# A change to a kernel

A Trainium2 kernel in Tile. Each change is traced through the code before it is run; then its result is given, and at the end why.

## The inputs

From the reference program:

~~~python
D_MODEL = 1024
BATCH = 1
SEQ = 512
DEPTH = 2
HEAD_DIM = 64
N_HEADS_A = D_MODEL // (2 * HEAD_DIM)
N_HEADS_B = D_MODEL // (2 * HEAD_DIM)
N_KV_B = N_HEADS_B // 4
N_HEADS_C = D_MODEL // HEAD_DIM
WINDOW_B = 128
DILATION_PAIRS = ((128, 1), (512, 4), (2048, 16))
BLOCK = 128
D_FF = 4 * D_MODEL
EPS = 1e-6
EVEN_IN_WIDTH = 3 * N_HEADS_A * HEAD_DIM + N_HEADS_B * HEAD_DIM + 2 * N_KV_B * HEAD_DIM
EVEN_MIX_WIDTH = (N_HEADS_A + N_HEADS_B) * HEAD_DIM
ODD_IN_WIDTH = 3 * N_HEADS_C * HEAD_DIM + N_HEADS_C
ODD_MIX_WIDTH = N_HEADS_C * HEAD_DIM
kernel_name = "hybrid_dilated_swa_sink_fox_sqrelu"
_drawn_inputs = setup_inputs
def setup_inputs(seed: int = 0) -> dict:
    key = jax.random.key(seed)
    ks = jax.random.split(key, 18)
    n_even = (DEPTH + 1) // 2
    n_odd = DEPTH // 2
    d = D_MODEL
    def nrm(k, shape, fan_in):
        return jax.random.normal(k, shape, jnp.float32) * fan_in ** -0.5
    def gain(k, shape):
        return 1.0 + 0.02 * jax.random.normal(k, shape, jnp.float32)
    return {
        "x": jax.random.normal(ks[0], (BATCH, SEQ, d), jnp.float32),
        "g_mix": gain(ks[1], (DEPTH, d)),
        "g_mlp": gain(ks[2], (DEPTH, d)),
        "w_in_even": nrm(ks[3], (n_even, d, EVEN_IN_WIDTH), d),
        "a_q_gain": gain(ks[4], (n_even, HEAD_DIM)),
        "a_k_gain": gain(ks[5], (n_even, HEAD_DIM)),
        "b_q_gain": gain(ks[6], (n_even, HEAD_DIM)),
        "b_k_gain": gain(ks[7], (n_even, HEAD_DIM)),
        "b_sinks": 0.5 * jax.random.normal(ks[8], (n_even, N_HEADS_B), jnp.float32),
        "w_out_even": nrm(ks[9], (n_even, EVEN_MIX_WIDTH, d), EVEN_MIX_WIDTH),
        "w_in_odd": nrm(ks[10], (n_odd, d, ODD_IN_WIDTH), d),
        "b_forget": jax.random.uniform(ks[11], (n_odd, N_HEADS_C), jnp.float32, 2.0, 6.0),
        "c_q_gain": gain(ks[12], (n_odd, HEAD_DIM)),
        "c_k_gain": gain(ks[13], (n_odd, HEAD_DIM)),
        "w_out_odd": nrm(ks[14], (n_odd, ODD_MIX_WIDTH, d), ODD_MIX_WIDTH),
        "w_up": nrm(ks[15], (DEPTH, d, D_FF), d),
        "w_down": nrm(ks[16], (DEPTH, D_FF, d), D_FF),
    }
def setup_inputs(seed=0):
    import zlib
    import numpy as np
    out = dict(_drawn_inputs(seed))
    spreads = {}
    factors = {'g_mix': 4.632,
     'a_q_gain': 8.0,
     'a_k_gain': 8.0,
     'b_q_gain': 8.0,
     'b_k_gain': 8.0,
     'c_q_gain': 8.0,
     'c_k_gain': 8.0,
     'b_sinks': 64.0}
    for name, (base, spread) in spreads.items():
        noise = np.random.default_rng([zlib.crc32(name.encode()), seed]).standard_normal(out[name].shape)
        drawn = base * np.exp(spread * noise) if base else spread * noise
        out[name] = __import__('jax').numpy.asarray(drawn.astype(out[name].dtype))
    for name, factor in factors.items():
        out[name] = (out[name] * factor).astype(out[name].dtype)
    return out
~~~

## The kernel

This version passes the check below. Parts that the changes do not touch are left out, as marked.

~~~python
# ... lines 1 to 4 stand in the diff
from concourse import mybir
from concourse.masks import make_identity
F32 = mybir.dt.float32
F32R = mybir.dt.float32r
BF16 = mybir.dt.bfloat16
I32 = mybir.dt.int32
AF = mybir.ActivationFunctionType
OP = mybir.AluOpType
AX = mybir.AxisListType
PSUM = bass.MemoryType.PSUM
P = 128
S = 512
D = 1024
DC = D // P
NT = S // P
FF = 4096
HD = 64
EPS = 1e-6
BIG = 1e30
HA = 8
HC = 16
RAW = 4
NHI = 7
NLO = 7
PAT_OP = (('pool', 'pool'), ('pool', 'dve'), ('pool', 'dve'), ('act', 'pool'))
SQ = (4, 4, 5, 5, 6, 6, 7, 7, 10)
R = 6
PAT_START = (('act', 'dve'), ('act', 'dve'))
WARM = 24
# ... lines 34 to 39 stand in the diff
XL = ((0, 0, 256), (0, 256, 512), (1, 0, 512), (1, 0, 0))
SQP = 5
SENG_W = 'vvvv'
FIN15 = (0, 0, 1, 3, 5)
REST = 11
UNP = True
LD1 = 6
PRE0 = 3
LS = 2
FIN = (0, 0, 1, 1, 2)
FIND = (0, 3, 7, 12, 17)
SCALE = (12, 14, 16, 18)
FIN12 = (0, 5)
RPL = 22
SC3 = (1, 3, 5, 7)
STATS = 3
# ... lines 56 to 62 stand in the diff
YLO = 'dve'
SSQ = "vector"
def trunk(ctx, tc, x, g_mix, g_mlp, w_in_even, a_q_gain, a_k_gain, b_q_gain, b_k_gain, b_sinks,
          w_out_even, w_in_odd, b_forget, c_q_gain, c_k_gain, w_out_odd, w_up, w_down, out):
    nc = tc.nc
    slopes = (2.0 ** (-8.0 * np.arange(1, 17) / 16)).astype(np.float32)
    consts = ctx.enter_context(tc.tile_pool(name="consts", bufs=1))
    small = ctx.enter_context(tc.tile_pool(name="small", bufs=2))
    act = ctx.enter_context(tc.tile_pool(name="act", bufs=14))
    wp = ctx.enter_context(tc.tile_pool(name="wp", bufs=3))
    ps = ctx.enter_context(tc.tile_pool(name="ps", bufs=1, space=PSUM))
    dram = ctx.enter_context(tc.tile_pool(name="dram", bufs=1, space=bass.MemoryType.DRAM))
    def bank(tag, name):
        return ps.tile([P, 512], F32, tag=tag, bufs=BANKS[tag], name=name)
    def slot(name):
        return act.tile([P, 2, 512], F32R, tag="act", name=name)
    def acc_slot(name):
        return act.tile([P, 2, 512], F32, tag="acc", bufs=4, name=name)
    ident = consts.tile([P, P], F32, name="ident")
    make_identity(nc, ident)
    identb = consts.tile([P, P], BF16, name="identb")
    nc.vector.tensor_copy(identb, ident)
    ones = consts.tile([P, P], F32, name="ones")
    nc.vector.memset(ones, 1.0)
    warm = consts.tile([P, 1], F32, name="warm")
    nc.scalar.activation(warm, ones[:, :1], AF.Exp)
    gcol = consts.tile([P, 40], F32, name="gcol")
    gg = consts.tile([P, 3], F32, name="gg")
    nsink = consts.tile([P, HA], F32, name="nsink")
    bfor = consts.tile([P, HC], F32, name="bfor")
    maskb = consts.tile([P, P], BF16, name="maskb")
    nc.gpsimd.memset(maskb, 0.0)
    nc.gpsimd.affine_select(out=maskb, in_=maskb, pattern=[[-1, P]], compare_op=OP.is_ge, fill=-BIG,
                            base=0, channel_multiplier=1)
    xsp = dram.tile([DC // 2, P, 2, 512], F32, name="xsp")
# ... lines 98 to 103 stand in the diff
        y, t1 = (small.tile([P, NT * 8], F32, tag=f"rsq{i}", name="rsq")[:, :NT * n]
                 .rearrange("p (t h) -> p t h", h=n) for i in range(2))
        b = small.tile([P, NT * 8], I32, tag="rsqb", name="rsqb")[:, :NT * n].rearrange("p (t h) -> p t h", h=n)
        nc.vector.tensor_scalar(b, v.bitcast(I32), 1, None, op0=OP.logical_shift_right)
        nc.vector.tensor_scalar(y.bitcast(I32), b, -1.0, float(0x5f3759df), op0=OP.mult, op1=OP.add)
        for k in range(3):
            nc.vector.scalar_tensor_tensor(t1, v, -0.5, y, op0=OP.mult, op1=OP.mult)
            nc.vector.tensor_mul(t1, t1, y)
            nc.vector.scalar_tensor_tensor(dst if k == 2 else y, t1, 1.5, y, op0=OP.add, op1=OP.mult)
    def col_stats(ms):
        v = small.tile([P, NT], F32, tag="msv", name="msv")
        nc.vector.tensor_scalar(v, ms, 1.0 / D, EPS, op0=OP.mult, op1=OP.add)
        nc.vector.tensor_scalar_mul(ecol, v, EPS)
        rsqrt_small(rcol.unsqueeze(2), v.unsqueeze(2))
    def in_order(m):
        if cnt["start"]:
            tc.keep_in_program_order(m)
    def split(dst_h, dst_l, src, eng, lo="dve"):
        if eng == "act":
            in_order(nc.scalar.copy(dst_h, src))
        elif eng == "pool":
            nc.gpsimd.tensor_scalar(dst_h, src, 1.0, 1.0, op0=OP.mult, op1=OP.mult)
        else:
            nc.vector.tensor_copy(dst_h, src)
        in_order((nc.gpsimd if lo == "pool" else nc.vector).tensor_sub(dst_l, src, dst_h.bitcast(F32)))
    def scale_split(dst_h, dst_l, src, g):
        in_order(nc.scalar.activation(dst_h, src, AF.Copy, scale=g))
        in_order(nc.vector.scalar_tensor_tensor(dst_l, src, g, dst_h.bitcast(F32), op0=OP.mult, op1=OP.subtract))
    def mm3(o, wh, wl, xh, xl, start, stop, pin=False, more=False):
        m = nc.tensor.matmul(o, wh, xh, start=start, stop=False, skip_group_check=more)
        if pin:
            tc.keep_in_program_order(m)
        nc.tensor.matmul(o, wl, xh, start=False, stop=False, skip_group_check=more)
        nc.tensor.matmul(o, wh, xl, start=False, stop=stop, skip_group_check=more)
# ... lines 138 to 144 left out
        raw = wp.tile([P, kw, w], F32, tag="wraw", bufs=RAW, name="wraw")
# ... lines 146 to 155 left out
    def layer_attention(li, hT, w_in, w_out, stats=None):
        with ExitStack() as c2:
            ap = c2.enter_context(tc.tile_pool(name=f"att{li}", bufs=1, reuse_waits="tile"))
            if li == 0:
                dist = ap.tile([P, 512], mybir.dt.float16, tag="dist", name="dist")
                lt = ap.tile([P, 512], F32, tag="lt", name="lt")
                lb = ap.tile([P, 256], BF16, tag="lb", name="lb")
            vset = [ap.tile([P, NT, 4, P], F32R, tag=f"v{i}", name=f"v{i}") for i in range(2)]
            p3 = ap.tile([P, 2, 512], F32R, tag="PT3", name="PT3")
            nc.gpsimd.memset(p3[:, :, 256:384].bitcast(F32), 0.0)
            def project(cols, use, pat=PAT_ATT, ahead=False):
                n = sum(b - a for a, b in cols)
                outs = [bank("pA", f"pj{t}") for t in range(NT)]
                pairs = 0
                kw = 4 if n == 256 else 2
                w = 1024 // kw if n <= 512 and n in (256, 512) else n
                for k0 in range(0, DC, kw):
                    srcs, o = [], 0
                    for a, b in cols:
                        srcs.append((0, o, w_in[k0 * P:(k0 + kw) * P, a:b]))
                        o += b - a
                    ws = load_w(srcs, w, kw, pat)
                    if ahead:
                        yield 0
                    last = k0 + kw == DC
                    for m in range(NT if last else kw):
                        for k, t in ([(k0 + kk, m) for kk in range(kw)] if last else [(k0 + m, t) for t in range(NT)]):
                            kk = k - k0
                            o = outs[t][:, :n]
                            ts = slice(t * P, (t + 1) * P)
                            xh, xl = hT[k][:, 0, ts], hT[k][:, 1, ts]
                            hi, lo = ws[kk]
                            nc.tensor.matmul(o, xh, hi[:, :n], start=k == 0, stop=False)
                            nc.tensor.matmul(o, xh, lo[:, :n], start=False, stop=False)
                            nc.tensor.matmul(o, xl, hi[:, :n], start=False, stop=k == DC - 1)
                            pairs += 1
                            if pairs % GRAIN == 0:
                                yield GRAIN / 32 * n
                use(outs)
                yield 0
            def norm_heads(outs, nh, sq_tag="sq", sq_bufs=1 + li):
                w = nh * HD
# ... lines 198 to 216 stand in the diff
                for t in range(NT):
                    nc.tensor.transpose(pt[:, t * P:(t + 1) * P], qk[t // 2][:, t % 2, off:off + P], ident)
                return pt
            def prep_q(qk, off):
                pt = head_T(qk, off)
                both = act.tile([P, 2, 512], F32R, tag="acc", bufs=4, name="qs")
                nc.scalar.copy(both[:, 0], pt)
                nc.vector.tensor_sub(both[:, 1], pt, both[:, 0].bitcast(F32))
                q = ap.tile([P, 2, 512], F32R, tag="Q", bufs=2, name="Q")
                for h in range(2):
                    r = slice(h * HD, (h + 1) * HD)
                    r2 = slice((1 - h) * HD, (2 - h) * HD)
                    nc.sync.dma_start(q[r, h].bitcast(F32), both[r, 0].bitcast(F32))
                    nc.sync.dma_start(q[r2, h].bitcast(F32), both[r, 1].bitcast(F32))
                return q
            def prep_k(qk, off, g):
                pt = head_T(qk, off)
                both = act.tile([P, 2, 512], F32R, tag="acc", bufs=4, name="ks")
                scale_split(both[:, 0], both[:, 1], pt, g)
                ks = []
                for h in range(2):
                    k = ap.tile([P, 2, 512], F32R, tag="K", bufs=3, name="K")
                    r = slice(h * HD, (h + 1) * HD)
                    for r2 in (r, slice((1 - h) * HD, (2 - h) * HD)):
                        nc.sync.dma_start(k[r2].bitcast(F32), both[r].bitcast(F32))
                    ks.append(k)
                return ks
            def prep_v(outs, off, nh, i):
                V = vset[i % 2]
                for t in range(NT):
                    src = outs[t][:, off:off + nh * HD].rearrange("p (h d) -> p h d", d=HD)
                    scale_split(V[:, t, :nh, :HD], V[:, t, :nh, HD:], src, rcol[:, t:t + 1])
                return V
            def scores(q, k, j, kind, h, pr):
                bias = ap.tile([P, 512], F32, tag="bias", bufs=2, name="bias")
                if kind == "a":
                    nc.vector.scalar_tensor_tensor(bias, dist, -8.0 * float(slopes[HA + h]), lt, op0=OP.mult, op1=OP.add)
                elif kind == "b":
                    nc.vector.scalar_tensor_tensor(bias[:, :256], dist[:, 256:], -8.0 * float(slopes[h]), lb,
                                                   op0=OP.mult, op1=OP.add)
                else:
                    nc.sync.dma_start(bias, csp[h:h + 1, :].to_broadcast([P, S]))
                negm = small.tile([P, NT], F32, tag="negm", name="negm")
                den = small.tile([P, NT], F32, tag="den", name="den")
                rden = small.tile([P, NT], F32, tag="rden", name="rden")
                ps_ = []
                for i in range(NT):
                    qs = q[:, j, i * P:(i + 1) * P]
                    s = bank("pB", "S")
                    if kind == "b":
                        k0 = max(i - 1, 0) * P
                        n, nv = 256, (P if i == 0 else 256)
                    else:
                        k0 = 0
                        nv = (i + 1) * P
                        n = max(nv, 256)
                    nc.tensor.matmul(s[:, :n], qs, k[:, 0, k0:k0 + n], start=True, stop=False)
                    nc.tensor.matmul(s[:, :n], qs, k[:, 1, k0:k0 + n], start=False, stop=kind != "c")
# ... lines 275 to 277 left out
                    elif kind == "a":
# ... lines 279 to 281 left out
                    p = ap.tile([P, (i + 1) * P + (4 if i < 2 else 0)], F32, tag=f"P{i}", bufs=2, name="P")
# ... lines 283 to 286 left out
                    nc.vector.tensor_tensor_reduce(
                        out=p[:, :nv], in0=s[:, :nv], in1=b, op0=OP.add, op1=OP.min, scale=-0.125,
# ... lines 289 to 291 left out
                    pr.append(p)
                    ps_.append(p[:, :nv])
                    if i >= 2:
                        i0 = 0 if i == 2 else 3
                        nc.vector.reciprocal(rden[:, i0:i + 1], den[:, i0:i + 1])
                        for n in range(i0, i + 1):
                            if PSC[n] == "a":
                                nc.scalar.activation(ps_[n], ps_[n], AF.Copy, scale=rden[:, n:n + 1])
                            else:
                                nc.gpsimd.tensor_scalar(ps_[n], ps_[n], rden[:, n:n + 1], 1.0, op0=OP.mult, op1=OP.mult)
                    yield
            def values(pr, kind, V, vs, yf, j):
                pts = []
                for c in range(NT):
                    pt = bank("pB", "PT")
                    blocks = [i for i in range(c, NT) if kind != "b" or i <= c + 1]
                    n = len(blocks) * P
                    for i in blocks:
                        kb = c - (max(i - 1, 0) if kind == "b" else 0)
                        nc.tensor.transpose(pt[:, (i - c) * P:(i - c + 1) * P],
                                            pr[i][:, kb * P:(kb + 1) * P], ident)
# ... lines 313 to 316 left out
                    elif c == 2:
# ... lines 318 to 322 left out
                    nc.scalar.copy(dst[:, 0], pt[:, :n])
                    nc.vector.tensor_sub(dst[:, 1], pt[:, :n], dst[:, 0].bitcast(F32))
                    pts.append((rhs, cols))
                    yield
                po = bank("pB", "O")
                for n_, c in enumerate((0, 2, 1, 3) if kind == "b" else (0, 1, 2, 3)):
                    rhs, cols = pts[c]
                    for part in range(2):
                        nc.tensor.matmul(po[:, cols], V[:, c, vs], rhs[:, part], start=n_ == 0 and part == 0,
                                         stop=n_ == 3 and part == 1, skip_group_check=True)
                r = slice(j * HD, (j + 1) * HD)
                nc.scalar.copy(yf[r], po[HD:])
                nc.vector.tensor_add(yf[r], po[:HD], yf[r])
                yield
            ys = [None] * 8
            def head_values(prev):
                if prev is None:
                    return
                pr, kind, V, vs, yf, j, n = prev
                yield from values(pr, kind, V, vs, yf, j)
                if j:
                    y = slot(f"y{li}_{n}")
                    ys[n] = y
                    split(y[:, 0], y[:, 1], yf, "act", YLO)
            last_head = [None]
            pair = []
            def attend(get, koff, V, vslot, kind, h0, np_, y0, then=None):
                for p_ in range(np_):
                    q, kk = pair.pop(0) if pair else get(p_)
                    yf = ap.tile([P, 512], F32, tag="yf", bufs=1, name="yf")
                    yield
                    for j in range(2):
                        h = h0 + 2 * p_ + j
                        pr = []
                        old = head_values(last_head[0])
# ... lines 358 to 366 stand in the diff
                            yield
                        last_head[0] = (pr, kind, V(), vslot(2 * p_ + j), yf, j, y0 + p_)
            def last_values():
                for _ in head_values(last_head[0]):
                    yield
                last_head[0] = None
            def chain(*gens):
                for g in gens:
                    yield from g
            def run(att, dense, points):
                a = d = 0
# ... lines 378 to 389 stand in the diff
                if dense is not None:
                    for _ in dense:
                        pass
            accs = []
            def out_weights(pairs, c0):
                np_ = len(pairs)
                w = 1024 // np_
                runs, k = [], 0
                while k < np_:
                    m = k
                    while m + 1 < np_ and pairs[m + 1] == pairs[m] + 1:
                        m += 1
                    runs.append((k, 0, w_out[pairs[k] * P:(pairs[m] + 1) * P, c0 * P:c0 * P + w]))
                    k = m + 1
                return load_w(runs, w, np_, PAT_OP)
            def out_part(pairs, first, finish=None, tiles=None):
# ... lines 406 to 411 stand in the diff
                        tiles[c0] = out_weights(pairs, c0)
                    ws = tiles[c0]
                    cw = slice(e * P, (e + 1) * P)
                    if first and c % 2 == 0:
                        xl = wp.tile([P, 2, 512], F32, tag="wraw", bufs=RAW, name="xl")
                        nc.sync.dma_start(xl, xsp[c // 2])
                        accs.append(acc_slot(f"acc{li}_{c // 2}"))
                    o = bank("pA", "op")
                    for kk, n in enumerate(pairs):
                        mm3(o, ws[kk][0][:, cw], ws[kk][1][:, cw], ys[n][:, 0], ys[n][:, 1], kk == 0, kk == np_ - 1)
                    a = accs[c // 2][:, c % 2]
# ... lines 423 to 429 stand in the diff
                def use(outs):
                    st["v", g] = prep_v(outs, 0, 4, i)
                return use
            def qk_use(key, nh, *sq):
                def use(outs):
                    st["qk", key] = norm_heads(outs, nh, *sq)
                return use
            def all_of(gen):
                for _ in gen:
                    pass
            if li == 0:
                def qk_a(g):
                    return project([(g * 256, g * 256 + 256), (512 + g * 256, 512 + g * 256 + 256)], qk_use(g, 8),
                                   *((PAT_START, True) if g == 0 else ()))
                def v_a(g):
                    return project([(1024 + g * 256, 1024 + g * 256 + 256)], v_use(g, 0), PAT_START if g == 0 else PAT_ATT)
                def get_a(g, p_):
                    qk = st["qk", g]
                    return prep_q(qk, p_ * P), prep_k(qk, 256 + p_ * P, gg[:, 0:1])
                def att_a(g, then=None):
                    return attend(lambda p_: get_a(g, p_), 256, lambda: st["v", g], lambda j: j, "a", 4 * g, 2, 2 * g, then)
                def kv_b():
                    def use(outs):
                        st["v", 3] = prep_v(outs, P, 2, 1)
                        st["k", "b"] = norm_heads(outs, 2)
                    return project([(2048, 2304)], use, PAT_START)
                def get_b(p_):
                    if p_ == 0:
                        st["kb"] = prep_k(st["k", "b"], 0, gg[:, 1:2])
                    k = st["kb"][p_ // 2]
                    return prep_q(st["qk", "b"], p_ * P), [k, k]
                def att_b(then):
                    return attend(get_b, 0, lambda: st["v", 3], lambda j: j // 4, "b", 0, 4, 4, then)
                tables, first, qk0 = make_tables(ap, dist, lt, lb), start(ap, hT), qk_a(0)
                next(tables)
                for i, n in enumerate((1, 1 + 8 // GRAIN, 1 + 8 // GRAIN, 1 + 8 // GRAIN)):
                    cnt["start"] = i < STARTPIN
                    next(first)
                    for _ in range(n):
                        next(qk0)
                    if i == 0:
                        next(tables)
                cnt["start"] = False
                for _ in range(8 // GRAIN):
                    next(qk0)
                next(first)
                all_of(qk0)
                all_of(v_a(0))
# ... lines 478 to 484 stand in the diff
                    return project([(g * 256, g * 256 + 256), (1024 + g * 256, 1024 + g * 256 + 256)], qk_use(g, 8))
                def v_c(g):
                    return project([(2048 + g * 256, 2048 + g * 256 + 256)], v_use(g, g))
                def vf_c():
                    def use(outs):
                        forget(ap, outs)
                        v_use(0, 0)(outs)
                    return project([(2048, 2304), (3072, 3088)], use, PAT_START)
                def get_c(g, p_):
                    qk = st["qk", g]
                    return prep_q(qk, p_ * P), prep_k(qk, 256 + p_ * P, gg[:, 2:3])
                def att_c(g):
                    return attend(lambda p_: get_c(g, p_), 256, lambda: st["v", g], lambda j: j, "c", 4 * g, 2, 2 * g,
                                  (("qk", g + 1), lambda p_: get_c(g + 1, p_)) if g < 3 else None)
                g = vf_c()
                for _ in range(STATS):
                    next(g)
                stats()
                all_of(g)
                all_of(qk_c(0))
# ... lines 505 to 511 stand in the diff
            return accs, finish
    def squares(c, a, ssum, pool, on_pool=0):
        if c == 0:
            nc.scalar.activation(ssum, a, AF.Square)
        else:
            sq = pool.tile([P, 512], F32, tag="b", bufs=2, name="sqx")
            nc.scalar.activation(sq, a, AF.Square)
            (nc.gpsimd if c < on_pool else nc.vector).tensor_add(ssum, ssum, sq)
    def token_sums(ssum, pin=False):
        pc = bank("pB", "pc")
        for t in range(NT):
            m = nc.tensor.matmul(pc[:, t:t + 1], ssum[:, t * P:(t + 1) * P], ones[:, :1], start=True, stop=True)
            if pin:
                tc.keep_in_program_order(m)
        return pc[:, :NT]
    def start(ap, hT):
        xt = [acc_slot(f"x{i}") for i in range(4)]
        def load_x(half, a, b):
            for i in range(2):
                nc.sync.dma_start(xt[2 * half + i][:, :, a:b],
                                  x[0, i * 256:(i + 1) * 256, half * 512 + a:half * 512 + b]
                                  .rearrange("(t p) d -> p t d", p=P))
        def gains(rows, n, o):
            pg = bank("pA", "pg")
            nc.tensor.transpose(pg[:, :n], rows[:n, :], ident[:n, :n])
            in_order(nc.vector.tensor_copy(gcol[:, o:o + n], pg[:, :n]))
        def chunk(c):
            pt = bank("pB", "xT")
            for t in range(NT):
                m = nc.tensor.transpose(pt[:, t * P:(t + 1) * P],
                                        xt[c // 4 * 2 + t // 2][:, t % 2, (c % 4) * P:(c % 4 + 1) * P], ident)
                if PEPIN:
                    in_order(m)
            h = slot(f"h0_{c}")
            scale_split(h[:, 0], h[:, 1], pt, gcol[:, c:c + 1])
            hT.append(h)
            def spill():
                if c % 2 == 0:
                    xs.append(ap.tile([P, 2, 512], F32, tag="qk", bufs=4, name="xs"))
                nc.scalar.copy(xs[-1][:, c % 2], pt)
# ... lines 552 to 555 left out
        for _ in range(WARM):
            nc.tensor.matmul(w[:, :P], identb, identb, start=True, stop=True)
        xs, todo = [], []
        ms = small.tile([P, 2, NT], F32, tag="ms0", name="ms0")
        rows = ap.tile([P, P], F32, tag="P0", bufs=2, name="rows")
        nc.sync.dma_start(rows[:16], g_mix.rearrange("l (c p) -> (l c) p", p=P))
        for pair, (half, a, b) in enumerate(XL):
            if b:
                load_x(half, a, b)
            if pair == 0:
                gains(rows, 16, 0)
            for c in (2 * pair, 2 * pair + 1):
                todo.append(chunk(c))
            yield
# ... lines 570 to 572 left out
            if pair % 2:
                half = pair // 2
                for t in range(NT):
                    junk = ap.tile([P, 512], F32, tag="sq", bufs=1, name="junk")
                    m = nc.scalar.activation(junk, xt[2 * half + t // 2][:, t % 2], AF.Square,
# ... lines 578 to 582 left out
        for i, g in enumerate((a_q_gain, a_k_gain, b_q_gain, b_k_gain, c_q_gain, c_k_gain)):
            nc.sync.dma_start(rows[16 + i:17 + i, :].rearrange("o (r d) -> o r d", r=2),
                                bass.AP(tensor=g.tensor, offset=g.offset, ap=[[HD, 1], [0, 2], [1, HD]]))
        sink = small.tile([P, HA], F32, tag="sink", name="sink")
        nc.sync.dma_start(sink, bass.AP(tensor=b_sinks.tensor, offset=b_sinks.offset, ap=[[0, P], [1, HA]]))
        nc.gpsimd.tensor_scalar(nsink, sink, -1.0, 1.0, op0=OP.mult, op1=OP.mult)
# ... lines 589 to 592 left out
        nc.vector.tensor_mul(gg, gcol[:, 32:38:2], gcol[:, 33:38:2])
        yield
    def make_tables(ap, dist, lt, lb):
# ... lines 596 to 603 left out
        in_order(nc.vector.tensor_scalar(lt, dist, 128.0, None, op0=OP.is_le))
        for m in (3, 15):
            in_order(nc.vector.tensor_scalar(mi, di, m, None, op0=OP.bitwise_and))
            in_order(nc.vector.tensor_scalar(f, mi, 0.0, None, op0=OP.is_equal))
            in_order(nc.vector.tensor_add(lt, lt, f))
        in_order(nc.vector.tensor_scalar(f, dist, 0.0, None, op0=OP.is_ge))
        in_order(nc.vector.tensor_mul(lt, lt, f))
        yield
        in_order(nc.vector.tensor_scalar(f, lt, 0.0, -8.0 * BIG, op0=OP.is_equal, op1=OP.mult))
        for n in (2, 3):
            in_order(nc.vector.tensor_scalar(mf, lt, float(n), float(8 * np.log(n)), op0=OP.is_equal, op1=OP.mult))
            in_order(nc.vector.tensor_add(f, f, mf))
        in_order(nc.vector.tensor_copy(lt, f))
        in_order(nc.vector.tensor_scalar(f[:, :256], dist[:, 256:], 0.0, -8.0 * BIG, op0=OP.is_lt, op1=OP.mult))
        in_order(nc.vector.tensor_scalar(lb, dist[:, 256:], 128.0, -8.0 * BIG, op0=OP.is_ge, op1=OP.mult))
        in_order(nc.vector.tensor_add(lb, lb, f[:, :256]))
        yield
    def forget(ap, outs):
        z = ap.tile([P, NT, HC], F32, tag="fz", name="fz")
        for t in range(NT):
            nc.vector.scalar_tensor_tensor(z[:, t], outs[t][:, 256:256 + HC], rcol[:, t:t + 1], bfor,
                                           op0=OP.mult, op1=OP.add)
        pz = bank("pB", "pz")
        for t in range(NT):
# ... lines 628 to 633 left out
        nc.vector.scalar_tensor_tensor(lf, pz[:HC], 0.0, e, op0=OP.min, op1=OP.subtract)
        nc.vector.tensor_scalar_mul(lf, lf, -8.0)
        one = ap.tile([HC, S], F32, tag="sq", bufs=2, name="one")
        nc.vector.memset(one, 1.0)
        cc = ap.tile([HC, S], F32, tag="yf", bufs=1, name="cc")
        nc.vector.tensor_tensor_scan(cc, one, lf, 0.0, op0=OP.mult, op1=OP.add)
        nc.scalar.dma_start(csp, cc)
    def mlp(li, accs, attention_end, last):
        with ExitStack() as c2:
            mp = c2.enter_context(tc.tile_pool(name=f"mlp{li}", bufs=1, reuse_waits="tile"))
# ... lines 644 to 656 left out
            def halves(dst_h, dst_l, src):
                sca(nc.scalar.copy(dst_h, src))
                late.append(lambda: vec(nc.vector.tensor_sub(dst_l, src, dst_h.bitcast(F32))))
# ... lines 660 to 664 left out
            def finish(c, a):
                scale_split(xin[:, 0, c], xin[:, 1, c], a, gcol[:, 16 + 8 * li + c:17 + 8 * li + c])
# ... lines 667 to 677 left out
            def mean_squares():
                if last:
                    vec(nc.vector.tensor_scalar(r2col, token_sums(ssum, True), 1.0 / D, EPS, op0=OP.mult, op1=OP.add))
# ... lines 681 to 684 left out
                vec(nc.vector.tensor_scalar(ssum, pr, 1.0 / D, EPS, op0=OP.mult, op1=OP.add))
# ... lines 686 to 690 left out
            def scale_residual(dp, eng="gg"):
                for e in range(2):
                    scale(accs[dp][:, e], eng[e])
            r2col = small.tile([P, NT], F32, tag="r2col", name="r2col")
            items = [("U", u) for u in range(4)]
            for g in range(4):
                if g < 3:
                    items.append(("U", 4 * g + 4))
                if last:
                    items.append(("T", g))
# ... lines 701 to 705 left out
            for j, it in enumerate(items):
                first.append(len(pos))
                pos += [(j, p) for p in range({"D": 7, "T": 28}.get(it[0], 4))]
            NP = len(pos)
            raws, sums, ready, res, store = {}, {}, {}, {}, {}
            wd = w_down[li].rearrange("(u e p) c -> e p u c", e=2, p=P)
            def load(j):
# ... lines 713 to 715 left out
                raws[j] = [wp.tile([P, 4, 256], F32, tag="wraw", bufs=RAW, name="wraw") for _ in range(2)]
                for h in range(2):
                    if it[0] != "U":
                        src = wd[h, :, 4 * it[1]:4 * it[1] + 4, it[2] * 256:it[2] * 256 + 256]
                    else:
                        src = w_up[li, h * 512:(h + 1) * 512, it[1] * 256:it[1] * 256 + 256].rearrange(
# ... lines 722 to 724 left out
            def load_t(n):
                for j, it in enumerate(items):
                    q = LOADS.get(n - first[j]) if it[0] == "T" else None
                    if q is None:
                        continue
# ... lines 730 to 732 left out
                            r = wp.tile([P, 2, 512], F32, tag="wraw", bufs=RAW, name="wraw")
# ... lines 734 to 738 left out
            def sums_t(n):
# ... lines 740 to 744 left out
                a11, a12, a21, s = (raws.get((j, q, kp)) for q in (11, 12, 21, 22))
                if i == 1:
                    vec(nc.vector.tensor_add(s, a21, s))
                elif i == 2:
                    vec(nc.vector.tensor_sub(s, s, a11))
                elif i == 3:
                    vec(nc.vector.tensor_sub(a21, a11, a21))
                elif i == 4:
# ... lines 753 to 755 left out
            def ws(j, i):
# ... lines 757 to 761 left out
                op, x, y = {1: (OP.add, quarter(j, 21), quarter(j, 22)), 2: (OP.subtract, sums.get((j, 1)), quarter(j, 11)),
                            3: (OP.subtract, quarter(j, 11), quarter(j, 21)),
                            4: (OP.subtract, quarter(j, 12), sums.get((j, 2)))}[i]
# ... lines 765 to 769 left out
            ORDER = ((11, "b11", "X"), (1, "t1", "Z"), (2, "t2", "Y"), (4, "b22", "Z"), (3, "t3", "Y"), (12, "b21", "X"),
# ... lines 771 to 778 left out
            def prep(n):
# ... lines 780 to 782 left out
                if items[j][0] == "T":
                    i = {1: 22, 2: 22, 3: 21, 4: 22, 22: 220}.get(ORDER[p // 4][0], ORDER[p // 4][0])
# ... lines 785 to 798 left out
            def up(j, p, hi, lo):
                if p % 2 == 0:
                    res[j, p] = bank(("pA", "pB")[items[j][1] % 2 if last else j % 2], "up")
# ... lines 802 to 818 left out
            def direct_end(j, p):
# ... lines 820 to 827 left out
                h = slot("hn")
                g = gcol[:, 8 * (li + 1) + c:8 * (li + 1) + c + 1]
                sca(nc.scalar.activation(h[:, 0], a, AF.Copy, scale=g))
                vec(nc.vector.scalar_tensor_tensor(h[:, 1], a, g, h[:, 0].bitcast(F32), op0=OP.mult, op1=OP.subtract))
                squares(c, a, res["ssum2"], sq_pool)
                hn.append(h)
                if c % 2:
                    nc.scalar.dma_start(xsp[dp], accs[dp])
            def product(j, p, hi, lo):
                it = items[j]
                _, name, bk = ORDER[p]
# ... lines 839 to 849 left out
            def product_t(j, p, hi, lo):
                i, k = divmod(p, 4)
                _, name, bk = ORDER[i]
                new = (j, bk) not in res
                if new:
                    res[j, bk] = [bank("pB" if bk == "Z" else "pA", bk) for _ in range(2)]
# ... lines 856 to 858 left out
                if p == 2:
                    res[j, "Y"] = [bank("pA", "Y") for _ in range(2)]
# ... lines 861 to 871 left out
                if j == len(items) - 1 and i == 6:
                    res["end", k] = hi, lo
                    block(0, k, hi, lo)
                    if k == 3:
                        for kk in range(4):
                            block(1, kk, *res["end", kk])
# ... lines 878 to 880 left out
            def combine_t(j, p):
                if p % 4 != 3:
                    return
                i, _, bk = ORDER[p // 4]
                for b in range(2):
                    o = res[j, bk][b]
                    if i == 11:
                        sca(nc.scalar.copy(res[j, "Y"][b], o))
                        continue
# ... lines 890 to 892 left out
                    vec(nc.vector.scalar_tensor_tensor(a, o, r2col[:, m:m + 1], a, op0=OP.mult, op1=OP.add))
# ... lines 894 to 896 left out
            def rest_T(n):
                e, t, b = n // 4, n // 2 % 2, n % 2
                if b == 0:
                    pool_, tag, bufs = {(0, 0): (act, "act", 14), (0, 1): (mp, "rest", 1)}.get((e, t), (act, "acc", 4))
# ... lines 901 to 906 left out
                sca(nc.scalar.copy(rest[e, t][:, b], pt))
# ... lines 908 to 913 left out
            def combine(j, p):
                i, _, bk = ORDER[p]
                o = res[j, bk]
                a = accs[items[j][2]]
                if i == 11:
                    sca(nc.scalar.copy(res[j, "Y"], o))
# ... lines 920 to 923 left out
            def unit_end(j):
                u = items[j][1]
                v = res[j]
                def square():
                    for e in range(2):
                        sca(nc.scalar.activation(v[:, e], v[:, e], AF.Square))
                def whole(e):
                    s = slot("s") if u < 15 else mp.tile([P, 2, 512], F32R, tag="t24", bufs=2, name="s")
                    halves(s[:, 0], s[:, 1], v[:, e])
                    store[u, e] = s
                def part(e):
                    sca(nc.scalar.activation(v[:, e], v[:, e], AF.Square))
# ... lines 936 to 939 left out
                if not last and u >= 12:
# ... lines 941 to 944 left out
                def b_part():
                    s = mp.tile([P, 2, 256], F32R, tag="b11", bufs=5, name="b11")
                    halves(s[:, 0], s[:, 1], v[:, 0, :256])
                    s2 = slot("b2")
# ... lines 949 to 951 left out
                def t_part(i):
                    if i and u % 4 == 0 and u:
                        s = mp.tile([P, 2, 512], F32R, tag="t24", bufs=2, name="t24")
                    else:
                        s = slot("t13" if i == 0 else "t24")
# ... lines 957 to 963 left out
            def at(n, f):
                todo.setdefault(n, []).append(f)
            def plan(j):
# ... lines 967 to 970 left out
                if not last and u >= 12:
# ... lines 972 to 976 left out
            class sq_pool:
                @staticmethod
                def tile(shape, dt, tag=None, bufs=None, name=None):
                    return mp.tile([P, 512], F32, tag="sq", bufs=2, name=name)
# ... lines 981 to 983 left out
            if last:
# ... lines 985 to 991 left out
            def end(n):
# ... lines 993 to 996 left out
                if not last and items[j] == ("U", 15):
                    if p % 2:
                        unit_end(j)[p // 2]()
                elif n + 1 == NP or pos[n + 1][0] != j:
# ... lines 1001 to 1004 left out
            for _ in range(PRE0):
# ... lines 1006 to 1015 left out
            for n, (j, p) in enumerate(pos):
# ... lines 1017 to 1020 left out
                end(n - 1)
# ... lines 1022 to 1025 left out
            end(NP - 1)
# ... lines 1027 to 1031 left out
            if last:
                return None
            return hn, lambda: col_stats(token_sums(res["ssum2"]))
    accs, end = layer_attention(0, [], w_in_even[0], w_out_even[0])
    hT, stats = mlp(0, accs, end, False)
    accs, end = layer_attention(1, hT, w_in_odd[0], w_out_odd[0], stats)
    mlp(1, accs, end, True)
_INS = ["x", "g_mix", "g_mlp", "w_in_even", "a_q_gain", "a_k_gain", "b_q_gain", "b_k_gain", "b_sinks",
        "w_out_even", "w_in_odd", "b_forget", "c_q_gain", "c_k_gain", "w_out_odd", "w_up", "w_down"]
def kernel(**inputs):
    import concourse.bacc as bacc
    from concourse.bass_utils import run_bass_kernel_spmd
    nc = bacc.Bacc("TRN2", target_bir_lowering=False, num_devices=1)
    arrays, args = {}, []
    for name in _INS:
        a = np.ascontiguousarray(inputs[name])
        arrays[f"in_{name}"] = a
        args.append(nc.dram_tensor(f"in_{name}", a.shape, mybir.dt.from_np(a.dtype), kind="ExternalInput").ap())
    o = nc.dram_tensor("out_0", (1, S, D), F32, kind="ExternalOutput").ap()
    with tile.TileContext(nc) as tc:
        with ExitStack() as ctx:
# ... lines 1053 to 1055 left out
~~~

## The check

Each version is built for the chip and then run in the instruction-level simulator with its race detector on. The run must end, and the outputs must be finite and agree with the reference within bounds. A version can fail by a data race, a semaphore race, a deadlock, NaN or inf, wrong values, a read of memory that it has not written, or a refusal by the build. The simulator fills memory that was never written with NaN and refuses most reads of bytes that still belong to an earlier tile. Tile gives a tile its slot at its first write; tiles of one tag take their slots in the order in which the code first writes them, while other ready work may be reordered; a deadlock over slots is found when the kernel is built.

## Change 1, to the kernel above

~~~diff
--- before.py
+++ after.py
@@ -1,4 +1,4 @@
-from contextlib import ExitStack
+from contextlib import ExitStack, contextmanager
 import numpy as np
 import concourse.bass as bass
 import concourse.tile as tile
@@ -34,6 +34,8 @@
 PSC = 'ggga'
 GRAIN = 4
 PRE = 0
+LATER = 100
+LATER_PAIR = 40
 STARTPIN = 4
 JPIN = 1
 PEPIN = True
@@ -56,7 +58,7 @@
 PINS = 'pgva'
 TENG = 'vvvv'
 BANKS = {'pA': 4, 'pB': 4}
-SKEW = 200
+SKEW = 300
 LAGS = (1, 1, 1)
 PAT_MLP = (("act", "dve"),)
 PAT_ATT = (('pool', 'dve'), ('pool', 'pool'))
@@ -98,6 +100,11 @@
     csp = dram.tile([HC, S], F32, name="csp")
     rcol = consts.tile([P, NT], F32, name="rcol")
     ecol = consts.tile([P, NT], F32, name="ecol")
+    @contextmanager
+    def later(n):
+        tc.cur_priority += n
+        yield
+        tc.cur_priority -= n
     cnt = {"hi": 0, "start": STARTPIN}
     def rsqrt_small(dst, v):
         n = v.shape[2]
@@ -198,19 +205,21 @@
                 qk = [ap.tile([P, 2, 512], F32, tag="qk", bufs=4, name="qk") for _ in range(2)]
                 ss = small.tile([P, NT, 8], F32, tag="ss", name="ss")
                 for t in range(NT):
-                    q = qk[t // 2][:, t % 2, :w]
-                    nc.scalar.copy(q, outs[t][:, :w])
-                    sq = ap.tile([P, 512], F32, tag=sq_tag, bufs=sq_bufs, name="sq")
-                    nc.scalar.activation(sq[:, :w], outs[t][:, :w], AF.Square)
-                    nc.vector.reduce_sum(ss[:, t, :nh], sq[:, :w].rearrange("p (h d) -> p h d", d=HD), axis=AX.X)
-                v = small.tile([P, NT, 8], F32, tag="ssv", name="ssv")
-                nc.vector.scalar_tensor_tensor(v[:, :, :nh], ss[:, :, :nh], 1.0 / HD,
-                                               ecol.unsqueeze(2).to_broadcast([P, NT, nh]), op0=OP.mult, op1=OP.add)
-                rs = small.tile([P, NT, 8], F32, tag="rs", name="rs")
-                rsqrt_small(rs[:, :, :nh], v[:, :, :nh])
-                for t in range(NT):
-                    q = qk[t // 2][:, t % 2, :w].rearrange("p (h d) -> p h d", d=HD)
-                    nc.vector.tensor_mul(q, q, rs[:, t, :nh].unsqueeze(2).to_broadcast([P, nh, HD]))
+                    nc.scalar.copy(qk[t // 2][:, t % 2, :w], outs[t][:, :w])
+                with later(LATER):
+                    for t in range(NT):
+                        q = qk[t // 2][:, t % 2, :w]
+                        sq = ap.tile([P, 512], F32, tag=sq_tag, bufs=sq_bufs, name="sq")
+                        nc.scalar.activation(sq[:, :w], q, AF.Square)
+                        nc.vector.reduce_sum(ss[:, t, :nh], sq[:, :w].rearrange("p (h d) -> p h d", d=HD), axis=AX.X)
+                    v = small.tile([P, NT, 8], F32, tag="ssv", name="ssv")
+                    nc.vector.scalar_tensor_tensor(v[:, :, :nh], ss[:, :, :nh], 1.0 / HD,
+                                                   ecol.unsqueeze(2).to_broadcast([P, NT, nh]), op0=OP.mult, op1=OP.add)
+                    rs = small.tile([P, NT, 8], F32, tag="rs", name="rs")
+                    rsqrt_small(rs[:, :, :nh], v[:, :, :nh])
+                    for t in range(NT):
+                        q = qk[t // 2][:, t % 2, :w].rearrange("p (h d) -> p h d", d=HD)
+                        nc.vector.tensor_mul(q, q, rs[:, t, :nh].unsqueeze(2).to_broadcast([P, nh, HD]))
                 return qk
             def head_T(qk, off):
                 pt = bank("pB", "qkT")
@@ -358,9 +367,11 @@
                         for i, _ in enumerate(scores(q, kk[j], j, kind, h, pr)):
                             yield
                             if j and i == PRE and p_ + 1 < np_:
-                                pair.append(get(p_ + 1))
+                                with later(LATER_PAIR):
+                                    pair.append(get(p_ + 1))
                             elif j and i == PRE and then is not None and then[0] in st:
-                                pair.append(then[1](0))
+                                with later(LATER_PAIR):
+                                    pair.append(then[1](0))
                             if i >= LAGS["abc".index(kind)] and next(old, 0) is None:
                                 yield
                         for _ in old:
@@ -378,12 +389,13 @@
                 while att is not None:
                     (a0, d0), (a1, d1) = next((p, q) for p, q in zip(points, points[1:]) if a < q[0] or q is points[-1])
                     if dense is not None and d < d0 + (d1 - d0) * (a - a0) / (a1 - a0):
-                        c = next(dense, None)
-                        if c is None:
+                        c = next(dense, "end")
+                        if c == "end":
                             dense = None
-                        else:
+                        elif c is not None:
                             d += c
-                    elif next(att, "end") == "end":
+                            continue
+                    if next(att, "end") == "end":
                         att = None
                     else:
                         a += 1
@@ -406,6 +418,8 @@
                 np_ = len(pairs)
                 w = 1024 // np_
                 tiles = tiles or {}
+                while any(ys[n] is None for n in pairs):
+                    yield None
                 for c in range(DC):
                     c0, e = c // (w // P) * (w // P), c % (w // P)
                     if c0 not in tiles:
@@ -423,7 +437,7 @@
                     nc.vector.tensor_add(a, o, xl[:, c % 2] if first else a)
                     if finish is not None:
                         finish(c, a)
-                    yield 32 * np_
+                    yield 16 * np_
             tiles = {}
             st = {}
             def v_use(g, i):
@@ -478,7 +492,7 @@
                 run(chain(att_a(0, (("qk", "b"), get_b)), att_b((("qk", 1), lambda p_: get_a(1, p_))), att_a(1), last_values()),
                     chain(kv_b(), project([(1536, 2048)], qk_use("b", 8)), qk_a(1), v_a(1),
                           out_part([0, 1, 4, 5], True), out_part([6, 7], False)),
-                    [(0, SKEW / 2), (33, 768 + SKEW), (109, 1536 + SKEW), (152, 2930)])
+                    [(0, SKEW), (33, 768 + SKEW), (109, 1536 + SKEW), (152, 2304)])
                 last = [2, 3]
             else:
                 def qk_c(g):
@@ -505,7 +519,7 @@
                 run(chain(*[att_c(g) for g in range(4)], last_values()),
                     chain(*[f(g) for g in range(1, 4) for f in (qk_c, v_c)],
                           out_part([0, 1, 2, 3], True), out_part([4, 5], False)),
-                    [(0, SKEW / 2), (33, 768 + SKEW), (71, 1536 + SKEW), (109, 2304 + SKEW), (152, 3700)])
+                    [(0, SKEW), (33, 768 + SKEW), (71, 1536 + SKEW), (109, 2304 + SKEW), (152, 3072)])
                 last = [6, 7]
             def finish(f):
                 all_of(out_part(last, False, f, tiles))
~~~

### Trace

1. The diff, hunk by hunk.
- Import of `contextmanager`; new constants `LATER = 100`, `LATER_PAIR = 40`; `SKEW` goes from 200 to 300.
- `later(n)` adds n to `tc.cur_priority` and subtracts it afterwards.
- `norm_heads`: four PSUM-to-SBUF copies into the `qk` tiles come first. The squares now read `q` in SBUF, and all the rest sits under `later(LATER)`. Tags: `qk`, sq, ss, ssv, rs.
- `attend`: the prefetched `get` calls run under `later(LATER_PAIR)`. Tags: Q, K, `acc` (qs, ks), pB.
- `run`: a dense value of None now means "not ready", and "end" means finished.
- `out_part`: yields None while any needed `ys[n]` is None, and yields `16 * np_` instead of `32 * np_`. Tags: `acc`, wraw, pA.
- The `points` lists of both layers change in their first and last entries.

2. `later`. Does the priority come back intact? It is added to and subtracted from, so the increments made inside survive. Neither `norm_heads` nor `get` is a generator, so no `yield` sits inside a `with` body. A balanced shift only.

3. `norm_heads`. Is `q` written before the squares read it? `nc.scalar.copy(qk[t // 2][:, t % 2, :w], ...)` for every t is traced first and covers exactly `:w`. The copy is fp32 to fp32, so the squares keep their values. The in-place `tensor_mul` comes after all the squares in trace order, and its write after those reads is a tracked dependency. ScalarE reading SBUF is legal. Closed.

4. `run`, the control flow. `project` yields 0 after `use`, and `elif c is not None` accepts 0 and continues. A None falls through to `next(att, "end")`, so attention advances. Can the final `for _ in dense` spin on None? Layer 0 waits for ys 0, 1, 4, 5 and then 6, 7, all of which attention sets before it ends; layer 1 waits for 0 to 5, likewise. No endless Python loop.

5. The scale of `a`. `values` yields 4 + 1 = 5 times and `scores` yields 4 times. The first head has no old values, so it takes 4 steps; every later head takes 9, and each pair adds one. `att_a(0)` takes 1+4+9+1+9+9 = 33; `att_b` takes 4 × 19 = 76, reaching 109; `att_a(1)` takes 38, reaching 147; `last_values` takes 5, reaching 152. These are the abscissas in `points`.

6. Does a larger SKEW trace a projection's `use` before its predecessor's readers? Layer 0: d = 768 (qk_b) at about a = 20. `get_a(0, 1)` is traced at about a = 6, so the first `qk` pair already has its readers. qk_a(1) ends at d = 1280, about a = 54, after `get_b(0)` at about 24. `v_a(1)` overwrites V0 at about a = 80, after the values of `att_a(0)` end at about 43. Layer 1: v_c(2) rewrites V0 at about 56 against about 43, and v_c(3) rewrites V1 at about 94 against about 81. These orders hold.

7. The `acc` tag remains. `prep_q` and `prep_k` take `act.tile(..., tag="acc", bufs=4)`, and `out_part` with `first` takes `accs.append(acc_slot(...))` at c = 0, 2, 4, 6 from the same four slots. The `accs` tiles stay live: `run` is followed by `out_part(last, False, f, tiles)`, which adds into them, and `mlp(li, accs, ...)` then uses them. Once the fourth is written, no slot is left for a qs or ks. Is every `get` traced before that?

8. The last `get` of layer 0 is `get_a(1, 1)`. `att_b` prefetches only `get_a(1, 0)`. In the first pair of `att_a(1)` the pair yield is number 110, head j = 0 gives 111 to 119, and j = 1, i = 0 gives 120. The code after that yield, `pair.append(get(p_ + 1))`, runs in the attention call made with a = 120.

9. The fourth acc of layer 0. The projections total 256+512+512+256 = 1536. `out_part([0, 1, 4, 5], True)` now yields 16 × 4 = 64 per c, so c = 6 is traced when d = 1536 + 6 × 64 = 1920 lies below the target.
- From (33, 1068) to (109, 1836) the target passes 1536 at a = 80. ys[5] is set while pair 2 of `att_b` runs its first head, around a = 81, so the None wait ends there.
- At a = 109 the target is 1836: c = 0 to 4 are traced and d = 1856.
- From (109, 1836) to (152, 2304) the slope is 468/43 = 10.88. At a = 111 the target is 1857.8, so c = 5 runs and d = 1920.
- At a = 117 the target is 1836 + 87.1 = 1923.1 > 1920, so c = 6 is traced, with `acc0_3` and its `tensor_add`.
That is three attention steps before `get_a(1, 1)`.

10. Was this order different before? There c = 6 stood at 1536 + 6 × 128 = 2304, with target 1736 + 27.77(a − 109), hence a = 130, after the `get` at 120. The change therefore reverses the order; the None wait does not help, as ys[5] is long set.

11. Consequence. In tag order `acc0_3` precedes the qs of `get_a(1, 1)`. All four slots then hold accs. The copy into `both[:, 0]` waits for an acc to be released. A release needs all of its accessors, among them the adds of `out_part([2, 3], ...)` and the MLP. Those need ys[3], which needs the q and k of `get_a(1, 1)`, which come from that very qs and ks. The cycle is closed and independent of engine timing, because the trace order is fixed by Python. Raising the priority number by 40 cannot put qs ahead of an acc traced earlier in the same tag.

12. Layer 1 has the same shape: the projections end at 2304, c = 6 stands at 2688, and the target 2604 + 10.88(a − 109) passes it at a = 117, while `get_c(3, 1)` is traced at a = 120. The same cycle would recur.

13. Weighing. The normalisation rewrite, the priority shifts and the V and `qk` reuse close. The one fault is the `acc` tag: three accs leave a slot and four leave none, and the fourth is traced at a = 117 before the last prefetch at a = 120, in both layers. It holds on every schedule that keeps tag order, and slot deadlocks are found at build time. The forecast is a deadlock over slots; the remaining doubt lies in the exact step count.

Verdict before the run: it deadlocks (chance of passing: 8 in 100).

### Result

The version deadlocked.

~~~text
DeadlockException: Deadlock detected!
Tile qs_2497 (needed by I-2498, InstTensorCopy from kernel.py::232) is waiting for a slot of tag 'acc' of pool 'act' (bufs=4); all of that tag's slots are held by acc0_0_2024, acc0_1_2151, acc0_2_2324, acc0_3_2448.
Tile wraw_2998 (needed by I-3000, InstDMACopy from kernel.py::737) is waiting for a slot of tag 'wraw' (without tag= or offset=, a tile's tag is its name) of pool 'wp' (bufs=4); all of that tag's slots are held by wraw_2866, wraw_2971, wraw_2972, wraw_2997.
If the tiles on a line above must be live at the same time, raise bufs= for their tag or give some of them another tag.
  line 1065, in kernel: with tile.TileContext(nc) as tc:
~~~

## Trying a fix

Steps 8 to 11 found it: the message's `qs_2497` is the `qs` of `get_a(1, 1)`, and its four holders `acc0_0_2024` to `acc0_3_2448` are the `accs`. The `wraw` line is likely downstream. The fourth `acc_slot` must follow the last `get`, in both layers (step 12).

~~~diff
--- before.py
+++ after.py
@@ -370,4 +370,6 @@
                                 with later(LATER_PAIR):
                                     pair.append(get(p_ + 1))
+                                if then is None:
+                                    st["last"] = True
                             elif j and i == PRE and then is not None and then[0] in st:
                                 with later(LATER_PAIR):
@@ -422,4 +424,6 @@
                     yield None
                 for c in range(DC):
+                    while first and c == DC - 2 and "last" not in st:
+                        yield None
                     c0, e = c // (w // P) * (w // P), c % (w // P)
                     if c0 not in tiles:
~~~

Only `att_a(1)` and `att_c(3)` have no `then`, so the flag is set right after the last `get` of each layer. Until then `out_part` yields None at c = 6, holding three accs; `qs` and then `ks` can pass through the fourth slot. The gate precedes the weights and `xl`, so it holds no new `wraw` tile. Attention still advances, so the wait ends. Left-out lines and the altered priorities could hide a second fault, but the other tag orders counted hold. Chance of passing: 85 in 100.

The patched version passed the check.

The run confirms that with the last `get` first the kernel builds and passes; it was not run on a chip, and the second layer's gate was not tested alone. The patch cures the fault: qs and ks pass before the fourth acc. It gives up c = 6 in the steps up to that `get`. "must follow the last `get`" holds only while they share the tag and it has four slots; a later c = 6 in `points` is another place.

## Why change 1 failed

The rule is the check's: tiles of one tag are first written in code order. The lines at fault are `yield 16 * np_` and `SKEW = 300`. The lower end point `(152, 2304)` by itself only delays c = 6; with it and the old `SKEW = 200`, c = 6 would come at a = 123. Before the change, `yield 32 * np_` kept it behind the last prefetch.

On a chip. The build stops while the instructions are being ordered, so no program exists and nothing reaches a chip.

The trace in hindsight. The forecast was right. Steps 8 and 9 decided it, and they hold: the fourth acc at a = 117, the last prefetch at a = 120. The message confirms the order on which step 13's doubt about the step count bore: the fourth acc holds a slot and is numbered before the waiting `qs`. It does not show the step numbers themselves. Step 12's second-layer crossing recounts correctly (2688 passed at a = 117), but no run showed that cycle: the failing build stopped on first-layer tiles, and the patched version gates both layers. Step 11 rests on the check's stated tag order.

To carry over. When a change to pacing constants moves generators against each other, recount where each long-lived tile of a shared tag is first written against the last short-lived tile of that tag. If the long-lived ones fill every slot first and their release depends on the short-lived one, the build deadlocks.
